# A change to a kernel

A Trainium2 kernel in Tile. Each change is traced through the code before it is run; then its result is given, and at the end why.

## The inputs

From the reference program:

~~~python
D_MODEL = 1024
BATCH = 1
SEQ = 2048
DEPTH = 1
GRID_W = 64
HEAD_DIM = 64
A_HEADS = D_MODEL // (2 * HEAD_DIM)
A_KV_HEADS = A_HEADS // 4
A_WINDOW = 128
A_BLOCK = 128
B_HEADS = D_MODEL // (2 * HEAD_DIM)
B_KH_MAX = 8
B_KW = 16
D_FF = 4 * D_MODEL
EPS = 1e-6
A_WIDTH = A_HEADS * HEAD_DIM
A_KV_WIDTH = A_KV_HEADS * HEAD_DIM
B_WIDTH = B_HEADS * HEAD_DIM
IN_WIDTH = A_WIDTH + 2 * A_KV_WIDTH + 3 * B_WIDTH + 2 * D_MODEL
kernel_name = "hybrid_window_gqa_natten_gated_encoder"
_drawn_inputs = setup_inputs
def setup_inputs(seed: int = 0) -> dict:
    key = jax.random.key(seed)
    ks = jax.random.split(key, 14)
    f32 = jnp.float32
    def nrm(k, shape, scale):
        return jax.random.normal(k, shape, f32) * scale
    return {
        "x": nrm(ks[0], (BATCH, SEQ, D_MODEL), 1.0),
        "norm_mix": 1.0 + nrm(ks[1], (DEPTH, D_MODEL), 0.02),
        "w_in": nrm(ks[2], (DEPTH, D_MODEL, IN_WIDTH), D_MODEL ** -0.5),
        "b_gate": nrm(ks[3], (DEPTH, 2 * D_MODEL), 0.01),
        "sink": nrm(ks[4], (DEPTH, A_HEADS), 0.5),
        "rpb": nrm(ks[5], (DEPTH, B_HEADS, 2 * B_KH_MAX - 1, 2 * B_KW - 1), 0.1),
        "w_proj_a": nrm(ks[6], (DEPTH, A_WIDTH, D_MODEL), A_WIDTH ** -0.5),
        "w_proj_b": nrm(ks[7], (DEPTH, B_WIDTH, D_MODEL), B_WIDTH ** -0.5),
        "w_out": nrm(ks[8], (DEPTH, D_MODEL, D_MODEL), D_MODEL ** -0.5),
        "norm_mlp": 1.0 + nrm(ks[9], (DEPTH, D_MODEL), 0.02),
        "w_up": nrm(ks[10], (DEPTH, D_MODEL, D_FF), D_MODEL ** -0.5),
        "w_down": nrm(ks[11], (DEPTH, D_FF, D_MODEL), D_FF ** -0.5),
        "norm_final": 1.0 + nrm(ks[12], (D_MODEL,), 0.02),
    }
def setup_inputs(seed=0):
    import zlib
    import numpy as np
    out = dict(_drawn_inputs(seed))
    spreads = {}
    factors = {'norm_mix': 8.0,
     'b_gate': 39.19,
     'sink': 8.0,
     'rpb': 6.998,
     'norm_mlp': 9.203,
     'norm_final': 8.252}
    for name, (base, spread) in spreads.items():
        noise = np.random.default_rng([zlib.crc32(name.encode()), seed]).standard_normal(out[name].shape)
        drawn = base * np.exp(spread * noise) if base else spread * noise
        out[name] = __import__('jax').numpy.asarray(drawn.astype(out[name].dtype))
    for name, factor in factors.items():
        out[name] = (out[name] * factor).astype(out[name].dtype)
    return out
~~~

## The kernel

This version passes the check below.

~~~python
from contextlib import ExitStack, nullcontext
import concourse.bass as bass
import concourse.tile as tile
from concourse import mybir
from concourse.masks import make_identity
from concourse._compat import with_exitstack
F32 = mybir.dt.float32
F32R = mybir.dt.float32r
AF = mybir.ActivationFunctionType
ALU = mybir.AluOpType
PSUM = bass.MemoryType.PSUM
DRAM = bass.MemoryType.DRAM
D = 1024
S = 2048
HD = 64
AH = 8
BH = 8
FF = 4096
EPS = 1e-6
P = 128
KC = D // P
NB = 4
BT = 512
ROWS = 32
GW = 64
NEG = -1.0e30
O_QA, O_KA, O_VA, O_QB, O_KB, O_VB, O_GA, O_GB = 0, 512, 640, 768, 1280, 1792, 2304, 3328
B_R0 = [0, 4, 12, 20]
B_NR = [12, 16, 16, 12]
B_C0 = [0, 8, 24, 40]
B_W = [24, 32, 32, 24]
B_USE = [(0, 1), (0, 2), (0, 2), (1, 2), (1, 2), (2, 2), (2, 2), (3, 1)]
T_ROWS = 26
T_RO = 12
T_COFF = [8, 8, 8, 15]
T_W = [24, 32, 32, 24]
JT = [0, 1, 1, 2]
IT = [0, 1, 1, 2]
def bias_layout():
    off, at = {}, 0
    start = []
    for j in (0, 1, 3):
        start.append(at)
        for i in (0, 1, 3):
            off[(JT[j], IT[i])] = at - start[-1]
            at += B_NR[i] * B_W[j]
        start.append(at)
    return off, start, at
def host_constants():
    import numpy as np
    q = np.arange(128)[:, None]
    k = np.arange(384)[None, :] - 128
    dist = np.abs(q - k)
    da = np.where(dist <= 128, -dist.astype(np.float32), np.float32(NEG)).astype(np.float32)
    off, start, total = bias_layout()
    mb = np.zeros((128, total), np.float32)
    at = 0
    for j in (0, 1, 3):
        for i in (0, 1, 3):
            r = 8 * i + np.arange(8)[::-1]
            c = 16 * j + np.arange(16)[::-1]
            kr = B_R0[i] + np.arange(B_NR[i])
            kc = B_C0[j] + np.arange(B_W[j])
            rs = np.clip(r - 4, 0, ROWS - 8)
            cs = np.clip(c - 8, 0, GW - 16)
            okr = (kr[None] >= rs[:, None]) & (kr[None] < rs[:, None] + 8)
            okc = (kc[None] >= cs[:, None]) & (kc[None] < cs[:, None] + 16)
            ok = okr[:, None, :, None] & okc[None, :, None, :]
            n = B_NR[i] * B_W[j]
            mb[:, at : at + n] = np.where(ok.reshape(128, n), np.float32(0), np.float32(NEG))
            at += n
    return da, mb
@with_exitstack
def encoder_layer(ctx, tc, x, norm_mix, w_in, b_gate, sink, rpb, w_pa, w_pb, w_out,
                  norm_mlp, w_up, w_down, norm_final, dist_a, mask_b, out):
    nc = tc.nc
    V, A, G, PE, SY = nc.vector, nc.scalar, nc.gpsimd, nc.tensor, nc.sync
    def pool(name, side=None, space=None, stack=None):
        kw = {"reuse_waits": "tile"} if space is not DRAM else {}
        if side:
            kw["side"] = side
        if space:
            kw["space"] = space
        return (stack or ctx).enter_context(tc.tile_pool(name=name, bufs=1, **kw))
    cp = pool("cp", side="left")
    wp = pool("wp", side="right")
    dp = pool("dp", space=DRAM)
    pp = pool("pp", space=PSUM)
    n_ps = [0]
    def psum(tag, bufs):
        n_ps[0] += 1
        return pp.tile([P, 512], F32, tag=tag, bufs=bufs, name=f"{tag}_{n_ps[0]}")
    n_t = [0]
    def T(pl, shape, dt, tag, bufs):
        n_t[0] += 1
        return pl.tile(shape, dt, tag=tag, bufs=bufs, name=f"{tag}_{n_t[0]}")
    ident = cp.tile([P, P], F32, name="ident")
    make_identity(nc, ident)
    g_mix = cp.tile([P, KC], F32, name="g_mix")
    g_mlp = cp.tile([P, KC], F32, name="g_mlp")
    bg = cp.tile([P, 16], F32, name="bg")
    sink_t = cp.tile([P, AH], F32, name="sink_t")
    power = cp.tile([P, 1], F32, name="power")
    G.memset(power, -0.5)
    warm = cp.tile([P, 1], F32, name="warm")
    G.memset(warm, 1.0)
    A.activation(warm, warm, AF.Square)
    def flipped(t):
        (step, n), _ = t.ap
        return bass.AP(t.tensor, t.offset + P - 1, [[step, n], [P, 4], [-16, 8], [-1, 16]])
    def bcast(ap1d, n):
        return bass.AP(ap1d.tensor, ap1d.offset, [[0, P], [1, n]])
    qs_a = [dp.tile([2, P, S], F32, name=f"qs_a{t}") for t in range(4)]
    qs_b = [dp.tile([2, P, S], F32, name=f"qs_b{t}") for t in range(4)]
    ks_a = dp.tile([2, P, S], F32, name="ks_a")
    ks_b = [dp.tile([2, P, S], F32, name=f"ks_b{t}") for t in range(4)]
    vs_a = dp.tile([S, 2, P], F32, name="vs_a")
    vs_b = dp.tile([S, BH, P], F32, name="vs_b")
    zg = [[dp.tile([2, D, BT], F32, name=f"zg{b}")] for b in range(NB)]
    y_a = [dp.tile([256, S], F32, name=f"y_a{g}") for g in range(2)]
    y_b = [dp.tile([P, S], F32, name=f"y_b{t}") for t in range(4)]
    x2d = [dp.tile([BT, D], F32, name=f"x2d{b}") for b in range(NB)]
    tabs = [dp.tile([BH, T_ROWS * w], F32, name=f"tab{n}") for n, w in enumerate((24, 32, 24))]
    pending = []
    def put(dst, src):
        pending.append((dst, src))
    def flush(keep=0):
        while len(pending) > keep:
            A.dma_start(*pending.pop(0))
    def split_weights(raw, hl):
        A.copy(hl[:, 0], raw)
        G.tensor_tensor(out=hl[:, 1], in0=raw, in1=hl[:, 0].bitcast(F32), op=ALU.subtract)
    def slice_of(parts, pl=wp):
        raw = T(wp, [P, KC, P], F32, "raw", 2)
        at = 0
        for ap, n in parts:
            SY.dma_start(raw[:, at : at + n, :], ap.rearrange("(k p) f -> p k f", p=P))
            at += n
        hl = T(pl, [P, 2, KC, P], F32R, "whl", 2 if pl is wp else 1)
        split_weights(raw, hl)
        return hl
    def cols(w, c, n=P):
        return w[:, c : c + n]
    def mm3(ps, lh, ll, rh, rl, first, last):
        PE.matmul(ps, lh, rh, start=first, stop=False)
        PE.matmul(ps, lh, rl, start=False, stop=False)
        PE.matmul(ps, ll, rh, start=False, stop=last)
    def feature_tile(ps, hl, pages):
        hi, lo = pages
        for k in range(KC):
            mm3(ps, hl[:, 0, k, :], hl[:, 1, k, :], hi[k // 4][:, k % 4, :], lo[k // 4][:, k % 4, :],
                k == 0, k == KC - 1)
    last_dma = [None]
    def load_tile(pl, tag, bufs, rows):
        t = T(pl, [P, D], F32, tag, bufs)
        last_dma[0] = SY.dma_start(t, rows).ins
        return t
    def rstd_of(pl, t):
        st = T(pl, [P, 4], F32, "st", 4)
        junk = T(pl, [P, 512], F32, "junk", 1)
        for n in range(2):
            A.activation(junk, t[:, n * 512 : (n + 1) * 512], AF.Square, accum_out=st[:, n : n + 1])
        r = st[:, 2 : 3]
        V.scalar_tensor_tensor(out=r, in0=st[:, 0:1], scalar=D * EPS, in1=st[:, 1:2], op0=ALU.add, op1=ALU.add)
        G.tensor_tensor(out=r, in0=r, in1=power, op=ALU.pow)
        return r
    def normalised(pl, tiles):
        for t in tiles:
            V.tensor_scalar(t, t, rstd_of(pl, t), float(D) ** 0.5, ALU.mult, ALU.mult)
    def transposed(tiles, gain, pages, banks):
        hi, lo = pages
        for k in range(KC):
            ps = psum(*banks[k % len(banks)])
            for t in range(4):
                PE.transpose(ps[:, t * P : (t + 1) * P], tiles[t][:, k * P : (k + 1) * P], ident)
            h, l = hi[k // 4][:, k % 4, :], lo[k // 4][:, k % 4, :]
            A.activation(h, ps, AF.Copy, scale=gain[:, k : k + 1])
            V.scalar_tensor_tensor(out=l, in0=ps, scalar=gain[:, k : k + 1], in1=h.bitcast(F32),
                                   op0=ALU.mult, op1=ALU.subtract)
    def pages_of(pl, tag, bufs):
        return ([T(pl, [P, 4, BT], F32R, tag, bufs) for _ in range(2)],
                [T(pl, [P, 4, BT], F32R, tag, bufs) for _ in range(2)])
    s_h1 = ExitStack()
    s_h0 = ExitStack()
    s_x = ExitStack()
    h1 = pool("h1", side="left", stack=s_h1)
    h0 = pool("h0", side="left", stack=s_h0)
    xp = pool("xp", side="left", stack=s_x)
    xf = x[0]
    hp = []
    def make_h(b):
        pg = pages_of(h1 if b else h0, "hT", 12 if b else 4)
        tiles = [load_tile(xp, "xin", 8, xf[b * BT + t * P : b * BT + (t + 1) * P]) for t in range(4)]
        if b == 0:
            with tc.issue_after(last_dma[0]), nc.allow_non_contiguous_dma(reason="small per-feature vectors"):
                SY.dma_start(g_mix, norm_mix[0].rearrange("(k p) -> p k", p=P))
                SY.dma_start(g_mlp, norm_mlp[0].rearrange("(k p) -> p k", p=P))
                SY.dma_start(bg, b_gate[0].rearrange("(k p) -> p k", p=P))
                SY.dma_start(sink_t, bcast(sink[0], AH))
        normalised(xp, tiles)
        transposed(tiles, g_mix, pg, (("pt", 2), ("s", 2), ("pt", 2), ("s", 2), ("av", 1)))
        hp.append(pg)
    def qk_tile(pl, col, dst, scale, tiled=False, whl=wp):
        hl = slice_of([(cols(w_in[0], col), KC)], whl)
        yield
        for b in range(NB):
            ps = psum("mm", 3)
            feature_tile(ps, hl, hp[b])
            th = T(wp, [P, BT], F32, "z", 2)
            tl = T(pl, [P, BT], F32, "el", 2)
            if tiled:
                pv = ps.rearrange("p (r j c) -> p j r c", r=8, j=4)
                hv, lv, hr, lr = (flipped(t) for t in (th, tl, th.bitcast(F32R), tl.bitcast(F32R)))
                A.copy(hr, pv)
                V.tensor_tensor(out=lr, in0=pv, in1=hv, op=ALU.subtract)
            else:
                A.activation(th.bitcast(F32R), ps, AF.Copy, scale=scale)
                V.scalar_tensor_tensor(out=tl.bitcast(F32R), in0=ps, scalar=scale, in1=th,
                                       op0=ALU.mult, op1=ALU.subtract)
            flush()
            for e in range(2):
                for z, t in enumerate((th, tl)):
                    put(dst[e, z * 64 : z * 64 + 64, b * BT : (b + 1) * BT], t[e * 64 : e * 64 + 64, :])
            yield
    def v_tile(pl, col, dst):
        hl = slice_of([(cols(w_in[0], col), KC)])
        yield
        for b in range(NB):
            ps = psum("mm", 3)
            feature_tile(ps, hl, hp[b])
            vt = T(wp, [P, BT], F32, "z", 2)
            A.copy(vt, ps)
            p2 = psum("mm", 3)
            for t in range(4):
                PE.transpose(p2[:, t * P : (t + 1) * P], vt[:, t * P : (t + 1) * P], ident)
            flush()
            v2 = T(pl, [P, 4, 2, 2, 64], F32, "v2", 1)
            p2v = p2.rearrange("p (t e d) -> p t e d", t=4, e=2)
            A.copy(v2[:, :, :, 0].bitcast(F32R), p2v)
            V.tensor_tensor(out=v2[:, :, :, 1].bitcast(F32R), in0=p2v, in1=v2[:, :, :, 0], op=ALU.subtract)
            put(dst[b * BT : (b + 1) * BT].rearrange("(t p) e d -> p t (e d)", p=P),
                v2.rearrange("p t e z d -> p t (e z d)"))
            yield
    make_h(0)
    first = [qk_tile(xp, O_KA, ks_a, 1.0), v_tile(xp, O_VA, vs_a), qk_tile(xp, O_QA, qs_a[0], 0.125, whl=xp)]
    for f in first:
        next(f)
    for b in range(NB):
        if b + 1 < NB:
            make_h(b + 1)
        for f in first:
            next(f, None)
    for f in first:
        next(f, None)
    flush()
    s_x.close()
    s_a = ExitStack()
    ap_ = pool("ap", side="left", stack=s_a)
    rp = rpb[0]
    for n, (w, lo_rel) in enumerate(((24, -8), (32, -8), (24, -15))):
        tb = T(ap_, [BH, T_ROWS, w], F32, "v2", 1)
        G.memset(tb, 0.0)
        ncol = min(w, 15 - lo_rel + 1)
        first = 15 + lo_rel
        SY.dma_start(tb[:, T_RO - 7 : T_RO + 8, 0:ncol], rp[:, :, first : first + ncol])
        SY.dma_start(tabs[n], tb.rearrange("h r w -> h (r w)"))
    dist = T(ap_, [P, 384], F32, "dist", 1)
    SY.dma_start(dist, dist_a)
    bias_a = [None] * 2
    def make_bias_a(g):
        t = T(ap_, [P, 4, 384], F32, "biasa", 1)
        for h in range(4):
            G.tensor_scalar(t[:, h], dist, 2.0 ** -(4 * g + h + 1), 1.0, ALU.mult, ALU.mult)
        bias_a[g] = t
    done = []
    def attn_a(g, i):
        c0, c1 = (1 if i == 0 else 0), (2 if i == 15 else 3)
        lo, hi = c0 * P, c1 * P
        n = hi - lo
        base = (i - 1) * P
        q = T(ap_, [P, 4, P], F32R, "qa", 2)
        for t in range(2):
            SY.dma_start(q[:, 2 * t : 2 * t + 2, :].bitcast(F32),
                         qs_a[2 * g + t][:, :, i * P : (i + 1) * P].rearrange("e p t -> p e t"))
        ka = T(ap_, [P, 2, 384], F32R, "ka", 2)
        SY.dma_start(ka[:, 0, lo:hi].bitcast(F32), ks_a[g, :, base + lo : base + hi])
        SY.dma_start(ka[0:64, 1, lo:hi].bitcast(F32), ks_a[g, 64:128, base + lo : base + hi])
        SY.dma_start(ka[64:128, 1, lo:hi].bitcast(F32), ks_a[g, 0:64, base + lo : base + hi])
        v = T(ap_, [P, 3, P], F32R, "va", 3)
        SY.dma_start(v[:, c0:c1, :].bitcast(F32),
                     vs_a[base + lo : base + hi, g, :].rearrange("(c p) d -> p c d", p=P))
        s = T(ap_, [P, 4, 384], F32, "sa", 3)
        st = T(ap_, [P, 5, 4], F32, "sta", 4)
        mx, nm, sm, es, ri = (st[:, k, :] for k in range(5))
        for h in range(4):
            ps = psum("s", 2)
            PE.matmul(ps[:, :n], q[:, h, :], ka[:, 0, lo:hi], start=True, stop=False)
            PE.matmul(ps[:, :n], q[:, h, :], ka[:, 1, lo:hi], start=False, stop=True)
            V.tensor_tensor_reduce(out=s[:, h, lo:hi], in0=ps[:, :n], in1=bias_a[g][:, h, lo:hi], scale=1.0,
                                   scalar=sink_t[:, 4 * g + h : 4 * g + h + 1], op0=ALU.add, op1=ALU.max,
                                   accum_out=mx[:, h : h + 1])
        V.tensor_scalar(nm, mx, -1.0, None, ALU.mult)
        V.tensor_tensor(out=es, in0=sink_t[:, 4 * g : 4 * g + 4], in1=nm, op=ALU.add)
        A.activation(es, es, AF.Exp)
        for h in range(4):
            A.activation(s[:, h, lo:hi], s[:, h, lo:hi], AF.Exp, bias=nm[:, h : h + 1], accum_out=sm[:, h : h + 1])
        V.tensor_tensor(out=sm, in0=sm, in1=es, op=ALU.add)
        V.reciprocal(ri, sm)
        for h in range(4):
            G.tensor_scalar(s[:, h, lo:hi], s[:, h, lo:hi], ri[:, h : h + 1], 1.0, ALU.mult, ALU.mult)
        yield
        po = psum("av", 1)
        for c in range(c0, c1):
            pt = psum("pt", 2)
            for h in range(4):
                PE.transpose(pt[:, h * P : (h + 1) * P], s[:, h, c * P : (c + 1) * P], ident)
            ph = T(ap_, [P, 512], F32R, "ph", 3)
            pl = T(ap_, [P, 512], F32R, "pl", 3)
            A.copy(ph, pt)
            V.tensor_tensor(out=pl, in0=pt, in1=ph.bitcast(F32), op=ALU.subtract)
            PE.matmul(po, v[:, c, :], ph, start=c == c0, stop=False)
            last = PE.matmul(po, v[:, c, :], pl, start=False, stop=c == c1 - 1).ins
        done.append(last)
        t = T(ap_, [64, 512], F32, "ya", 2)
        A.copy(t, po[64:128, :])
        V.tensor_tensor(out=t, in0=po[0:64, :], in1=t, op=ALU.add)
        flush()
        put(y_a[g].rearrange("(h d) t -> d h t", d=64)[:, :, i * P : (i + 1) * P],
            t.rearrange("d (h q) -> d h q", h=4))
    def chain(gens):
        now = None
        for g in gens:
            next(g)
            if now is not None:
                yield from now
            now = g
        yield from now
    def drive(units, ahead=1):
        live = []
        for u in units:
            next(u)
            live.append(u)
            if len(live) > ahead:
                next(live.pop(0), None)
        for u in live:
            next(u, None)
    def paced(filler, pieces, total, rest, lag):
        for n in pieces:
            at = n * 32 // (total - rest) - lag if n < total - rest else 31
            with tc.issue_after(done[at]) if at >= 0 else nullcontext():
                next(filler, None)
    def units_a(g):
        make_bias_a(g)
        for i in range(16):
            yield attn_a(g, i)
    for _ in chain([qk_tile(ap_, O_QA + P, qs_a[1], 0.125)]):
        pass
    flush()
    dense = [qk_tile(ap_, O_QA + 2 * P, qs_a[2], 0.125), qk_tile(ap_, O_QA + 3 * P, qs_a[3], 0.125)]
    for t in range(4):
        dense.append(qk_tile(ap_, O_QB + t * P, qs_b[t], 1.0, tiled=True))
        dense.append(qk_tile(ap_, O_KB + t * P, ks_b[t], 0.125))
    fill = chain(dense)
    drive(units_a(0))
    paced(fill, range(8), 40, 0, 3)
    flush()
    drive(units_a(1))
    last_a = done[-1]
    paced(fill, range(8, 40), 40, 0, 3)
    del done[:]
    flush()
    s_a.close()
    def gate_tile(f, blocks):
        hl = slice_of([(cols(w_in[0], O_GA + f * P), KC)])
        yield
        for b in blocks:
            ps = psum("mm", 3)
            feature_tile(ps, hl, hp[b])
            z = T(wp, [P, BT], F32, "z", 2)
            A.copy(z, ps)
            A.dma_start(zg[b][0][f // 8, (f % 8) * P : (f % 8 + 1) * P, :], z)
            yield
    gates_0 = chain(gate_tile(f, (0,)) for f in range(16))
    s_v = ExitStack()
    vp = pool("vp", side="left", stack=s_v)
    with tc.issue_after(last_a):
        for _ in range(4):
            next(gates_0)
    hl = T(vp, [P, 2, KC, BT], F32R, "whl", 1)
    for half in range(2):
        raw = T(vp, [P, 4, BT], F32, "raw", 2)
        SY.dma_start(raw, w_in[0][half * BT : half * BT + BT, O_VB : O_VB + BT].rearrange("(k p) f -> p k f", p=P))
        split_weights(raw, hl[:, :, 4 * half : 4 * half + 4])
    for tok in range(0, S, P):
        ps = psum("mm", 3)
        hi, lo = hp[tok // BT]
        at = slice(tok % BT, tok % BT + P)
        for k in range(KC):
            mm3(ps, hi[k // 4][:, k % 4, at], lo[k // 4][:, k % 4, at], hl[:, 0, k, :], hl[:, 1, k, :], k == 0, k == KC - 1)
        v2 = T(vp, [P, BH, 2, 64], F32, "v2", 2)
        pv = ps.rearrange("p (e d) -> p e d", e=BH)
        A.copy(v2[:, :, 0].bitcast(F32R), pv)
        V.tensor_tensor(out=v2[:, :, 1].bitcast(F32R), in0=pv, in1=v2[:, :, 0], op=ALU.subtract)
        flush()
        put(vs_b[tok : tok + P], v2.rearrange("p e z d -> p e (z d)"))
    flush()
    s_v.close()
    for _ in gates_0:
        pass
    s_h0.close()
    s_b = ExitStack()
    bp = pool("bp", side="left", stack=s_b)
    boff, bstart, btotal = bias_layout()
    masks = T(bp, [P, btotal], F32, "masks", 1)
    SY.dma_start(masks, mask_b)
    jstart = {0: bstart[0], 1: bstart[2], 2: bstart[4]}
    jlen = {0: bstart[1] - bstart[0], 1: bstart[3] - bstart[2], 2: bstart[5] - bstart[4]}
    def make_bias_b(h, jt):
        j = (0, 1, 3)[jt]
        w = B_W[j]
        t = T(bp, [P, 1280], F32, "biasb", 2)
        for i in (0, 1, 3):
            n = B_NR[i] * w
            o = boff[(jt, IT[i])]
            first = h * T_ROWS * w + (B_R0[i] - 8 * i - 7 + T_RO) * w + (B_C0[j] - 16 * j - 15 + T_COFF[j])
            src = bass.AP(tabs[jt].tensor, tabs[jt].offset + first, [[w, 8], [1, 16], [1, n]])
            SY.dma_start(t[:, o : o + n], src)
        G.tensor_tensor(out=t[:, : jlen[jt]], in0=t[:, : jlen[jt]],
                        in1=masks[:, jstart[jt] : jstart[jt] + jlen[jt]], op=ALU.add)
        return t
    def load_k(h):
        k = T(bp, [P, S], F32R, "kb", 2)
        SY.dma_start(k.bitcast(F32), ks_b[h // 2][h % 2])
        return k
    def attn_b(h, j, k, bias):
        e, t = h % 2, h // 2
        w, jt = B_W[j], JT[j]
        kp = 4 * w
        q = T(bp, [P, 2, 4, P], F32R, "qb", 3)
        qv = qs_b[t][e].rearrange("p (i j t) -> p i j t", i=4, j=4)[:, :, j, :]
        SY.dma_start(q[:, 0].bitcast(F32), qv)
        SY.dma_start(q[0:64, 1].bitcast(F32), qv[64:128])
        SY.dma_start(q[64:128, 1].bitcast(F32), qv[0:64])
        yield
        v = T(bp, [P, 8, P], F32R, "vb", 2)
        vsrc = vs_b.rearrange("(c r w) e d -> c r w e d", r=4, w=GW)
        for r in range(4):
            SY.dma_start(v[r * w : (r + 1) * w].bitcast(F32),
                         vsrc[:, r, B_C0[j] : B_C0[j] + w, h, :].rearrange("c w d -> w c d"))
        st = T(bp, [P, 4, 4], F32, "stb", 4)
        mx, nm, sm, ri = (st[:, n, :] for n in range(4))
        kv = k.rearrange("p (r c) -> p r c", c=GW)
        s = []
        for i in range(4):
            n = B_NR[i] * w
            ps = psum("s", 2)
            for z in range(2):
                PE.matmul(ps[:, :n], q[:, z, i, :], kv[:, B_R0[i] : B_R0[i] + B_NR[i], B_C0[j] : B_C0[j] + w],
                          start=z == 0, stop=z == 1)
            o = boff[(jt, IT[i])]
            si = T(bp, [P, 512], F32, "sb", 10)
            V.tensor_tensor_reduce(out=si[:, :n], in0=ps[:, :n], in1=bias[:, o : o + n], scale=1.0, scalar=-3.0e38,
                                   op0=ALU.add, op1=ALU.max, accum_out=mx[:, i : i + 1])
            s.append(si)
        V.tensor_scalar(nm, mx, -1.0, None, ALU.mult)
        for i in range(4):
            n = B_NR[i] * w
            A.activation(s[i][:, :n], s[i][:, :n], AF.Exp, bias=nm[:, i : i + 1], accum_out=sm[:, i : i + 1])
        V.reciprocal(ri, sm)
        for i in range(4):
            n = B_NR[i] * w
            G.tensor_scalar(s[i][:, :n], s[i][:, :n], ri[:, i : i + 1], 1.0, ALU.mult, ALU.mult)
        yield
        flush()
        po = psum("av", 1)
        first = True
        for pair in range(4):
            pt = psum("pt", 2)
            at, pieces = 0, []
            for c in (2 * pair, 2 * pair + 1):
                i0, ni = B_USE[c]
                for i in range(i0, i0 + ni):
                    rr = (4 * c - B_R0[i]) * w
                    PE.transpose(pt[:kp, at + (i - i0) * P : at + (i - i0 + 1) * P], s[i][:, rr : rr + kp], ident)
                pieces.append((c, i0, ni, at))
                at += ni * P
            ph = T(bp, [P, 512], F32R, "phb", 3)
            pl = T(bp, [P, 512], F32R, "plb", 3)
            A.copy(ph[:kp, :at], pt[:kp, :at])
            V.tensor_tensor(out=pl[:kp, :at], in0=pt[:kp, :at], in1=ph[:kp, :at].bitcast(F32), op=ALU.subtract)
            if pair == 0:
                pieces.reverse()
            for c, i0, ni, o in pieces:
                for z, src in enumerate((ph, pl)):
                    last = PE.matmul(po[:, i0 * P : (i0 + ni) * P], v[:kp, c, :],
                              src[:kp, o : o + ni * P], start=first, stop=(c == 7 and z == 1),
                              skip_group_check=True).ins
                    first = False
        done.append(last)
        y = T(bp, [64, BT], F32, "yb", 2)
        A.copy(y, po[64:128, :])
        V.tensor_tensor(out=y, in0=po[0:64, :], in1=y, op=ALU.add)
        put(y_b[t].rearrange("(e d) (i j t) -> e d i j t", e=2, i=4, j=4)[e, :, :, j, :],
            y.rearrange("d (i t) -> d i t", i=4))
    def all_b():
        for h in range(BH):
            k = load_k(h)
            for j in range(4):
                if j != 2:
                    bias = make_bias_b(h, JT[j])
                u = attn_b(h, j, k, bias)
                next(u)
                yield u
    def ahead_of(units, n):
        ready = []
        for u in units:
            ready.append(u)
            if len(ready) > n:
                yield ready.pop(0)
        yield from ready
    fill = chain(gate_tile(f, (1, 2, 3)) for f in range(16))
    drive(ahead_of(all_b(), 1))
    flush()
    s_b.close()
    pg_r = pool("pg_r", side="right")
    s_4 = ExitStack()
    p4 = pool("p4", side="right", stack=s_4)
    def load_y(b):
        yh, yl = [], []
        for n in range(2):
            h = T(pg_r, [P, 4, BT], F32R, "page", 4)
            l = T(pg_r, [P, 4, BT], F32R, "page", 4)
            for c in range(4):
                raw = T(p4, [P, BT], F32, "yraw", 2)
                src = (y_a[c // 2][(c % 2) * P : (c % 2 + 1) * P] if n == 0 else y_b[c])[:, b * BT : (b + 1) * BT]
                SY.dma_start(raw, src)
                hc, lc = h[:, c], l[:, c]
                if n == 1:
                    raw = flipped(raw)
                    hc, lc = (t.rearrange("p (r j c) -> p j r c", r=8, j=4) for t in (hc, lc))
                A.copy(hc, raw)
                V.tensor_tensor(out=lc, in0=raw, in1=hc.bitcast(F32), op=ALU.subtract)
            yh.append(h)
            yl.append(l)
        return yh, yl
    first_y = load_y(0)
    paced(fill, range(48), 48, 5, 4)
    s_h1.close()
    h2e = pool("h2e", side="left")
    s_wo = ExitStack()
    pwo = pool("pwo", side="left", stack=s_wo)
    wo = []
    def load_wo(n):
        rv = T(p4, [P, D], F32, "xr", 5)
        SY.dma_start(rv, w_out[0][n * P : (n + 1) * P, :])
        hl = T(pwo, [P, 2, D], F32R, "wo", 8)
        A.copy(hl[:, 0], rv)
        V.tensor_tensor(out=hl[:, 1], in0=rv, in1=hl[:, 0].bitcast(F32), op=ALU.subtract)
        wo.append(hl)
    def x2_tiles(pl, tag, bufs, b):
        return [load_tile(pl, tag, bufs, x2d[b][t * P : (t + 1) * P]) for t in range(4)]
    for b in range(NB):
        yh, yl = first_y if b == 0 else load_y(b)
        mh = T(p4, [P, KC, BT], F32R, "mh", 1)
        ml = T(p4, [P, KC, BT], F32R, "ml", 1)
        for f in range(8):
            hl = slice_of([(cols(w_pa[0], f * P), 4), (cols(w_pb[0], f * P), 4)])
            parts = []
            for n in range(2):
                ps = psum("mm" if n == 0 else "s", 3 if n == 0 else 2)
                for c in range(4):
                    mm3(ps, hl[:, 0, 4 * n + c, :], hl[:, 1, 4 * n + c, :], yh[n][:, c], yl[n][:, c], c == 0, c == 3)
                g = T(wp if n else p4, [P, BT], F32, "z", 2)
                SY.dma_start(g, zg[b][0][n, f * P : (f + 1) * P, :])
                A.activation(g, g, AF.Sigmoid, bias=bg[:, 8 * n + f : 8 * n + f + 1])
                V.tensor_tensor(out=g, in0=ps, in1=g, op=ALU.mult)
                parts.append(g)
            G.tensor_tensor(out=parts[0], in0=parts[0], in1=parts[1], op=ALU.add)
            A.copy(mh[:, f], parts[0])
            V.tensor_tensor(out=ml[:, f], in0=parts[0], in1=mh[:, f].bitcast(F32), op=ALU.subtract)
            if b == 0:
                load_wo(f)
        if b == NB - 1:
            tiles = x2_tiles(p4, "xr", 5, 1)
            normalised(p4, tiles)
            h2_second = pages_of(pg_r, "page", 4)
            transposed(tiles, g_mlp, h2_second, (("av", 1),))
        tiles = []
        for t in range(4):
            row0 = b * BT + t * P
            xt = load_tile(p4, "xr", 5, xf[row0 : row0 + P])
            for c in range(2):
                xc = xt[:, c * BT : (c + 1) * BT]
                ps = psum("pt", 2)
                for k in range(KC):
                    mm3(ps, mh[:, k, t * P : (t + 1) * P], ml[:, k, t * P : (t + 1) * P],
                        wo[k][:, 0, c * BT : (c + 1) * BT], wo[k][:, 1, c * BT : (c + 1) * BT], k == 0, k == KC - 1)
                V.tensor_tensor(out=xc, in0=ps, in1=xc, op=ALU.add)
            flush()
            put(x2d[b][t * P : (t + 1) * P], xt)
            tiles.append(xt)
        if b == 0:
            h2_first = pages_of(h2e, "h2e", 4)
            flush()
            normalised(p4, tiles)
            transposed(tiles, g_mlp, h2_first, (("av", 1),))
    flush()
    s_4.close()
    s_wo.close()
    mp = pool("mp", side="left")
    gf = mp.tile([P, D], F32, name="gf")
    SY.dma_start(gf, bcast(norm_final, D))
    G.tensor_scalar(gf, gf, float(D) ** 0.5, 1.0, ALU.mult, ALU.mult)
    def finish(m, acc):
        for t in range(8):
            r = rstd_of(mp, acc[t])
            row0 = (8 * m + t) * P
            for c in range(2):
                half = acc[t][:, c * BT : (c + 1) * BT]
                V.scalar_tensor_tensor(out=half, in0=half, scalar=r,
                                       in1=gf[:, c * BT : (c + 1) * BT], op0=ALU.mult, op1=ALU.mult)
                SY.dma_start(out[0, row0 : row0 + P, c * BT : (c + 1) * BT], half)
    GF = 2
    NG = FF // P // GF
    pages = [h2_first, h2_second]
    old = None
    for m in range(2):
        acc = []
        for grp in range(NG):
            last = grp == NG - 1
            ats, wds = [], []
            if last and m == 0:
                nxt = x2_tiles(mp, "xin", 8, 2)
                normalised(mp, nxt)
            for f in range(grp * GF, (grp + 1) * GF):
                hl = slice_of([(cols(w_up[0], f * P), KC)])
                raw = T(mp, [P, D], F32, "rawd", 2)
                SY.dma_start(raw, w_down[0][f * P : (f + 1) * P, :])
                wd = T(mp, [P, 2, D], F32R, "wd", 3)
                split_weights(raw, wd)
                at = T(mp, [P, 2, 2 * BT], F32R, "at", 3)
                for b in range(2):
                    ps = psum("mm", 3)
                    feature_tile(ps, hl, pages[b])
                    r = T(wp, [P, BT], F32, "z", 2)
                    A.activation(r, ps, AF.Relu)
                    V.tensor_tensor(out=r, in0=r, in1=r, op=ALU.mult)
                    A.copy(at[:, 0, b * BT : (b + 1) * BT], r)
                    G.tensor_tensor(out=at[:, 1, b * BT : (b + 1) * BT], in0=r,
                                    in1=at[:, 0, b * BT : (b + 1) * BT].bitcast(F32), op=ALU.subtract)
                ats.append(at)
                wds.append(wd)
            if grp == 0:
                if old is not None:
                    finish(0, old)
                acc = x2_tiles(mp, "acc", 8, 2 * m) + x2_tiles(mp, "acc", 8, 2 * m + 1)
            if last and m == 0:
                pages = []
                for b in (2, 3):
                    if b == 3:
                        nxt = x2_tiles(mp, "xin", 8, 3)
                        normalised(mp, nxt)
                    pages.append(pages_of(h2e, "h2e", 4) if b == 2 else pages_of(pg_r, "page", 4))
                    transposed(nxt, g_mlp, pages[-1], (("mm", 3),))
            for t in range(8):
                for c in range(2):
                    ps = psum("s" if c else "pt", 2)
                    for n in range(GF):
                        mm3(ps, ats[n][:, 0, t * P : (t + 1) * P], ats[n][:, 1, t * P : (t + 1) * P],
                            wds[n][:, 0, c * BT : (c + 1) * BT], wds[n][:, 1, c * BT : (c + 1) * BT],
                            n == 0, n == GF - 1)
                    half = acc[t][:, c * BT : (c + 1) * BT]
                    V.tensor_tensor(out=half, in0=ps, in1=half, op=ALU.add)
        old = acc
    finish(1, acc)
_INS = ["x", "norm_mix", "w_in", "b_gate", "sink", "rpb", "w_proj_a", "w_proj_b", "w_out",
        "norm_mlp", "w_up", "w_down", "norm_final"]
_OUTS = [((1, 2048, 1024), "float32")]
def kernel(**inputs):
    import numpy as _np
    import concourse.bacc as _bacc
    import concourse.tile as _tile
    from concourse import mybir as _mybir
    from concourse.bass_utils import run_bass_kernel_spmd as _run
    nc = _bacc.Bacc("TRN2", target_bir_lowering=False, num_devices=1, dynamic_dma_scratch_size=1024)
    arrays, args = {}, []
    named = [(n, _np.ascontiguousarray(inputs[n])) for n in _INS]
    named += list(zip(("dist_a", "mask_b"), host_constants()))
    for name, a in named:
        arrays[f"in_{name}_dram"] = a
        args.append(nc.dram_tensor(f"in_{name}_dram", a.shape, _mybir.dt.from_np(a.dtype), kind="ExternalInput").ap())
    for i, (shape, dtype) in enumerate(_OUTS):
        dt = _mybir.dt.from_np(_np.dtype(dtype))
        args.append(nc.dram_tensor(f"out_{i}_dram", shape, dt, kind="ExternalOutput").ap())
    with _tile.TileContext(nc, schedule_with_timeline_sim=True) as tc:
        encoder_layer(tc, *args)
    r = _run(nc, [arrays], core_ids=[0])
    got = tuple(r.results[0][f"out_{i}_dram"] for i in range(len(_OUTS)))
    return got[0]
~~~

## The check

Each version is built for the chip and then run in the instruction-level simulator with its race detector on. The run must end, and the outputs must be finite and agree with the reference within bounds. A version can fail by a data race, a semaphore race, a deadlock, NaN or inf, wrong values, a read of memory that it has not written, or a refusal by the build. The simulator fills memory that was never written with NaN and refuses most reads of bytes that still belong to an earlier tile. Tile gives a tile its slot at its first write; tiles of one tag take their slots in the order in which the code first writes them, while other ready work may be reordered; a deadlock over slots is found when the kernel is built.

## Change 1, to the kernel above

~~~diff
--- before.py
+++ after.py
@@ -83,9 +83,11 @@
             kw["space"] = space
         return (stack or ctx).enter_context(tc.tile_pool(name=name, bufs=1, **kw))
     cp = pool("cp", side="left")
-    wp = pool("wp", side="right")
+    s_w = ExitStack()
+    wp = pool("wp", side="right", stack=s_w)
     dp = pool("dp", space=DRAM)
-    pp = pool("pp", space=PSUM)
+    s_pp = ExitStack()
+    pp = pool("pp", space=PSUM, stack=s_pp)
     n_ps = [0]
     def psum(tag, bufs):
         n_ps[0] += 1
@@ -522,7 +524,8 @@
     drive(ahead_of(all_b(), 1))
     flush()
     s_b.close()
-    pg_r = pool("pg_r", side="right")
+    s_pg = ExitStack()
+    pg_r = pool("pg_r", side="right", stack=s_pg)
     s_4 = ExitStack()
     p4 = pool("p4", side="right", stack=s_4)
     def load_y(b):
@@ -546,7 +549,7 @@
     first_y = load_y(0)
     paced(fill, range(48), 48, 5, 4)
     s_h1.close()
-    h2e = pool("h2e", side="left")
+    h2d = [dp.tile([D, BT], F32, name=f"h2d{b}") for b in range(NB)]
     s_wo = ExitStack()
     pwo = pool("pwo", side="left", stack=s_wo)
     wo = []
@@ -580,11 +583,6 @@
             V.tensor_tensor(out=ml[:, f], in0=parts[0], in1=mh[:, f].bitcast(F32), op=ALU.subtract)
             if b == 0:
                 load_wo(f)
-        if b == NB - 1:
-            tiles = x2_tiles(p4, "xr", 5, 1)
-            normalised(p4, tiles)
-            h2_second = pages_of(pg_r, "page", 4)
-            transposed(tiles, g_mlp, h2_second, (("av", 1),))
         tiles = []
         for t in range(4):
             row0 = b * BT + t * P
@@ -599,80 +597,272 @@
             flush()
             put(x2d[b][t * P : (t + 1) * P], xt)
             tiles.append(xt)
-        if b == 0:
-            h2_first = pages_of(h2e, "h2e", 4)
-            flush()
-            normalised(p4, tiles)
-            transposed(tiles, g_mlp, h2_first, (("av", 1),))
+        flush()
+        normalised(p4, tiles)
+        for k in range(KC):
+            ps = psum("av", 1)
+            for t in range(4):
+                PE.transpose(ps[:, t * P : (t + 1) * P], tiles[t][:, k * P : (k + 1) * P], ident)
+            ht = T(pwo, [P, BT], F32, "h2s", 3)
+            A.activation(ht, ps, AF.Copy, scale=g_mlp[:, k : k + 1])
+            put(h2d[b][k * P : (k + 1) * P, :], ht)
+            flush(1)
     flush()
     s_4.close()
+    s_pg.close()
+    s_w.close()
     s_wo.close()
-    mp = pool("mp", side="left")
-    gf = mp.tile([P, D], F32, name="gf")
+    s_pp.close()
+    pm = pool("pm", space=PSUM)
+    def bank():
+        n_ps[0] += 1
+        return pm.tile([P, 512], F32, tag="b", bufs=8, name=f"b_{n_ps[0]}")
+    def add(eng, out, a, b, op=ALU.add):
+        eng.tensor_tensor(out=out, in0=a, in1=b, op=op)
+    def split(src, hi, lo, eng):
+        A.copy(hi, src)
+        eng.tensor_tensor(out=lo, in0=src, in1=hi.bitcast(F32), op=ALU.subtract)
+    def mm3s(ps, lh, ll, rh, rl, first, last):
+        PE.matmul(ps, lh, rh, start=first, stop=False, skip_group_check=True)
+        PE.matmul(ps, lh, rl, start=False, stop=False, skip_group_check=True)
+        PE.matmul(ps, ll, rh, start=False, stop=last, skip_group_check=True)
+    def halves(t):
+        return t[:, 0:2], t[:, 2:4]
+    ats = [None] + [[dp.tile([P, 2, BT], F32, name=f"at{n}_{k}") for k in range(16)] for n in range(1, 8)]
+    s_up = ExitStack()
+    up_ = pool("up", side="right", stack=s_up)
+    def rawpage():
+        return T(up_, [P, 4, BT], F32, "raw", 5)
+    def up_weights(q):
+        ws = []
+        for p in range(2):
+            w = rawpage()
+            SY.dma_start(w, w_up[0][p * BT : (p + 1) * BT, q * BT : (q + 1) * BT].rearrange("(k p) f -> p k f", p=P))
+            ws.append(w)
+        return ws
+    def up_left(ws):
+        a11, a21 = ws[0][:, :, 0:256], ws[0][:, :, 256:512]
+        a12, a22 = ws[1][:, :, 0:256], ws[1][:, :, 256:512]
+        out = {}
+        def parts(src, eng):
+            hl = T(up_, [P, 2, 4, 256], F32R, "whl", 4)
+            split(src, hl[:, 0], hl[:, 1], eng)
+            return hl
+        out[1] = parts(a11, V)
+        s1 = T(up_, [P, 4, 256], F32, "S", 2)
+        add(V, s1, a21, a22)
+        out[5] = parts(s1, V)
+        add(V, a21, a11, a21, ALU.subtract)
+        s2 = T(up_, [P, 4, 256], F32, "S", 2)
+        add(V, s2, a22, a21, ALU.subtract)
+        out[6] = parts(s2, V)
+        out[2] = parts(a12, V)
+        out[7] = parts(a21, V)
+        out[4] = parts(a22, G)
+        add(V, a12, a12, s2, ALU.subtract)
+        out[3] = parts(a12, G)
+        return out
+    def up_right(m):
+        right = {}
+        b = [[None, None], [None, None]]
+        for j, p in ((0, 0), (1, 0), (1, 1), (0, 1)):
+            b[p][j] = rawpage()
+            SY.dma_start(b[p][j], h2d[2 * m + j][p * BT : (p + 1) * BT, :].rearrange("(k p) t -> p k t", p=P))
+        b11, b12, b21, b22 = b[0][0], b[0][1], b[1][0], b[1][1]
+        def parts(n, src):
+            hi = T(up_, [P, 4, BT], F32R, "bh", 14)
+            lo = T(up_, [P, 4, BT], F32R, "bh", 14)
+            for s, h, l in zip(halves(src), halves(hi), halves(lo)):
+                split(s, h, l, V)
+            right[n] = (hi, lo)
+        def adds(out, a, c, op):
+            for o, x, y in zip(halves(out), halves(a), halves(c)):
+                add(V, o, x, y, op)
+        parts(1, b11)
+        t1 = rawpage()
+        adds(t1, b12, b11, ALU.subtract)
+        parts(5, t1)
+        adds(b12, b22, b12, ALU.subtract)
+        adds(b11, b12, b11, ALU.add)
+        parts(6, b11)
+        parts(2, b21)
+        parts(7, b12)
+        adds(b21, b21, b11, ALU.subtract)
+        parts(4, b21)
+        parts(3, b22)
+        return right
+    def up_tmp():
+        return T(up_, [P, BT], F32, "c", 11)
+    def squared(c, src=None):
+        A.activation(c, c if src is None else src, AF.Relu)
+        A.activation(c, c, AF.Square)
+    def up_quad(m, q, lf, right):
+        x, y, z = [None] * 2, [None] * 2, [None] * 2
+        c1, u2, c11, c22 = [None] * 2, [None] * 2, [None] * 2, [None] * 2
+        def keep(n, a, c):
+            SY.dma_start(ats[n][2 * q + a][:, m], c)
+        for n in (1, 5, 6, 2, 7, 4, 3):
+            hl, (rh, rl) = lf[n], right[n]
+            for a in range(2):
+                if n == 1:
+                    x[a] = bank()
+                elif n == 5:
+                    z[a] = bank()
+                elif n == 6:
+                    y[a] = bank()
+                ps = {1: x, 2: x, 5: z, 3: z, 6: y, 7: y, 4: y}[n][a]
+                at = slice(a * P, (a + 1) * P)
+                for k in range(4):
+                    mm3s(ps, hl[:, 0, k, at], hl[:, 1, k, at], rh[:, k], rl[:, k], k == 0 and n in (1, 5, 6), k == 3)
+                if n == 1:
+                    c1[a] = up_tmp()
+                    A.copy(c1[a], ps)
+                elif n == 6:
+                    u2[a] = up_tmp()
+                    add(V, u2[a], ps, c1[a])
+                elif n == 2:
+                    c11[a] = up_tmp()
+                    squared(c11[a], ps)
+                    keep(1, a, c11[a])
+                elif n == 7:
+                    c22[a] = up_tmp()
+                    add(V, c22[a], ps, c1[a])
+                    add(V, c22[a], z[a], c22[a])
+                    squared(c22[a])
+                    keep(4, a, c22[a])
+                elif n == 4:
+                    add(V, c1[a], ps, c1[a])
+                    squared(c1[a])
+                    keep(2, a, c1[a])
+                elif n == 3:
+                    a11, a12, a21, a22 = c11[a], c1[a], u2[a], c22[a]
+                    add(V, a21, ps, a21)
+                    squared(a21)
+                    s1, s2, s4 = up_tmp(), up_tmp(), up_tmp()
+                    add(V, s1, a21, a22)
+                    keep(5, a, s1)
+                    add(V, a21, a11, a21, ALU.subtract)
+                    keep(7, a, a21)
+                    add(V, s2, s1, a11, ALU.subtract)
+                    keep(6, a, s2)
+                    add(V, s4, a12, s2, ALU.subtract)
+                    keep(3, a, s4)
+    for m in range(2):
+        right = up_right(m)
+        ws = up_weights(0)
+        for q in range(8):
+            lf = up_left(ws)
+            if q < 7:
+                ws = up_weights(q + 1)
+            up_quad(m, q, lf, right)
+    s_up.close()
+    dq = pool("dq", side="right")
+    def left(n, k, part=None):
+        raw = T(dq, [P, 2, BT], F32, "da", 4)
+        hl = T(dq, [P, 2, 2, BT], F32R, "dah", 4)
+        use = slice(0, 2) if part is None else slice(part, part + 1)
+        SY.dma_start(raw[:, use], ats[n][k][:, use])
+        split(raw[:, use], hl[:, 0, use], hl[:, 1, use], V)
+        return hl
+    def w_block(k, p, j):
+        f = 4 * (k // 2) + 2 * p + k % 2
+        w = T(dq, [P, BT], F32, "dw", 8)
+        SY.dma_start(w, w_down[0][f * P : (f + 1) * P, j * BT : (j + 1) * BT])
+        return w
+    t2 = [None] * 16
+    def right_raw(n, k):
+        if n == 1:
+            b11 = w_block(k, 0, 0)
+            b12, b22 = w_block(k, 0, 1), w_block(k, 1, 1)
+            t2[k] = T(dq, [P, BT], F32, "t2", 16)
+            add(V, b12, b22, b12, ALU.subtract)
+            add(V, t2[k], b12, b11)
+            return b11
+        if n == 6:
+            return t2[k]
+        w = w_block(k, *{2: (1, 0), 7: (0, 0), 5: (1, 1), 3: (1, 1), 4: (1, 0)}[n])
+        if n == 7:
+            add(V, w, t2[k], w, ALU.subtract)
+        elif n in (5, 4):
+            add(V, w, w, t2[k], ALU.subtract)
+        return w
+    def right_(n, k):
+        hl = T(dq, [P, 2, BT], F32R, "dwh", 4)
+        split(right_raw(n, k), hl[:, 0], hl[:, 1], V)
+        return hl
+    def row_of(i, t):
+        return (t // 4) * 1024 + i * BT + (t % 4) * P
+    def add_x2(c, i, j, t):
+        r = row_of(i, t)
+        xt = T(dq, [P, BT], F32, "x2", 3)
+        SY.dma_start(xt, x2d[r // BT][r % BT : r % BT + P, j * BT : (j + 1) * BT])
+        add(V, c, c, xt)
+    gf = T(dq, [P, D], F32, "gf", 1)
     SY.dma_start(gf, bcast(norm_final, D))
     G.tensor_scalar(gf, gf, float(D) ** 0.5, 1.0, ALU.mult, ALU.mult)
-    def finish(m, acc):
-        for t in range(8):
-            r = rstd_of(mp, acc[t])
-            row0 = (8 * m + t) * P
-            for c in range(2):
-                half = acc[t][:, c * BT : (c + 1) * BT]
-                V.scalar_tensor_tensor(out=half, in0=half, scalar=r,
-                                       in1=gf[:, c * BT : (c + 1) * BT], op0=ALU.mult, op1=ALU.mult)
-                SY.dma_start(out[0, row0 : row0 + P, c * BT : (c + 1) * BT], half)
-    GF = 2
-    NG = FF // P // GF
-    pages = [h2_first, h2_second]
-    old = None
-    for m in range(2):
-        acc = []
-        for grp in range(NG):
-            last = grp == NG - 1
-            ats, wds = [], []
-            if last and m == 0:
-                nxt = x2_tiles(mp, "xin", 8, 2)
-                normalised(mp, nxt)
-            for f in range(grp * GF, (grp + 1) * GF):
-                hl = slice_of([(cols(w_up[0], f * P), KC)])
-                raw = T(mp, [P, D], F32, "rawd", 2)
-                SY.dma_start(raw, w_down[0][f * P : (f + 1) * P, :])
-                wd = T(mp, [P, 2, D], F32R, "wd", 3)
-                split_weights(raw, wd)
-                at = T(mp, [P, 2, 2 * BT], F32R, "at", 3)
-                for b in range(2):
-                    ps = psum("mm", 3)
-                    feature_tile(ps, hl, pages[b])
-                    r = T(wp, [P, BT], F32, "z", 2)
-                    A.activation(r, ps, AF.Relu)
-                    V.tensor_tensor(out=r, in0=r, in1=r, op=ALU.mult)
-                    A.copy(at[:, 0, b * BT : (b + 1) * BT], r)
-                    G.tensor_tensor(out=at[:, 1, b * BT : (b + 1) * BT], in0=r,
-                                    in1=at[:, 0, b * BT : (b + 1) * BT].bitcast(F32), op=ALU.subtract)
-                ats.append(at)
-                wds.append(wd)
-            if grp == 0:
-                if old is not None:
-                    finish(0, old)
-                acc = x2_tiles(mp, "acc", 8, 2 * m) + x2_tiles(mp, "acc", 8, 2 * m + 1)
-            if last and m == 0:
-                pages = []
-                for b in (2, 3):
-                    if b == 3:
-                        nxt = x2_tiles(mp, "xin", 8, 3)
-                        normalised(mp, nxt)
-                    pages.append(pages_of(h2e, "h2e", 4) if b == 2 else pages_of(pg_r, "page", 4))
-                    transposed(nxt, g_mlp, pages[-1], (("mm", 3),))
-            for t in range(8):
-                for c in range(2):
-                    ps = psum("s" if c else "pt", 2)
-                    for n in range(GF):
-                        mm3(ps, ats[n][:, 0, t * P : (t + 1) * P], ats[n][:, 1, t * P : (t + 1) * P],
-                            wds[n][:, 0, c * BT : (c + 1) * BT], wds[n][:, 1, c * BT : (c + 1) * BT],
-                            n == 0, n == GF - 1)
-                    half = acc[t][:, c * BT : (c + 1) * BT]
-                    V.tensor_tensor(out=half, in0=ps, in1=half, op=ALU.add)
-        old = acc
-    finish(1, acc)
+    sums = {}
+    def squares(c, i, j, t):
+        if (i, t) not in sums:
+            sums[i, t] = T(dq, [P, 4], F32, "st", 16)
+        junk = T(dq, [P, BT], F32, "junk", 2)
+        A.activation(junk, c, AF.Square, accum_out=sums[i, t][:, j : j + 1])
+    def finish(c, i, t):
+        st = sums[i, t]
+        r = st[:, 2 : 3]
+        V.scalar_tensor_tensor(out=r, in0=st[:, 0:1], scalar=D * EPS, in1=st[:, 1:2], op0=ALU.add, op1=ALU.add)
+        G.tensor_tensor(out=r, in0=r, in1=power, op=ALU.pow)
+        o = out[0, row_of(i, t) : row_of(i, t) + P]
+        late, early = 1 - i, i
+        V.scalar_tensor_tensor(out=c[late], in0=c[late], scalar=r, in1=gf[:, late * BT : (late + 1) * BT],
+                               op0=ALU.mult, op1=ALU.mult)
+        A.activation(c[early], c[early], AF.Copy, scale=r)
+        for j in range(2):
+            SY.dma_start(o[:, j * BT : (j + 1) * BT], c[j])
+    def early(c, i, t):
+        j = i
+        add_x2(c, i, j, t)
+        squares(c, i, j, t)
+        G.tensor_tensor(out=c, in0=c, in1=gf[:, j * BT : (j + 1) * BT], op=ALU.mult)
+    X, Y, Z, W = ([T(dq, [P, BT], F32, tag, 8) for _ in range(8)] for tag in "XYZW")
+    for n in (1, 6, 2, 7, 5, 3, 4):
+        for group in ((range(8),) if n != 4 else (range(4), range(4, 8))):
+            part = None if n != 4 else group[0] // 4
+            banks = {t: bank() for t in group}
+            for k in range(16):
+                lf, rt = left(n, k, part), right_(n, k)
+                for t in group:
+                    at = slice((t % 4) * P, (t % 4 + 1) * P)
+                    mm3s(banks[t], lf[:, 0, t // 4, at], lf[:, 1, t // 4, at], rt[:, 0], rt[:, 1], k == 0, k == 15)
+            for t in group:
+                ps = banks[t]
+                if n == 1:
+                    A.copy(X[t], ps)
+                elif n == 6:
+                    add(V, Y[t], ps, X[t])
+                elif n == 2:
+                    add(V, X[t], ps, X[t])
+                elif n == 7:
+                    add(V, Z[t], ps, Y[t])
+                elif n == 5:
+                    p5 = T(dq, [P, BT], F32, "p5", 3)
+                    A.copy(p5, ps)
+                    add(V, W[t], ps, Z[t])
+                    add(V, Y[t], p5, Y[t])
+                elif n == 3:
+                    add(V, Y[t], ps, Y[t])
+                    squares(Y[t], 0, 1, t)
+                    finish((X[t], Y[t]), 0, t)
+                else:
+                    add(V, Z[t], ps, Z[t])
+                    squares(Z[t], 1, 0, t)
+                    finish((Z[t], W[t]), 1, t)
+            for t in group:
+                if n == 2:
+                    early(X[t], 0, t)
+                elif n == 5:
+                    add_x2(Y[t], 0, 1, t)
+                    add_x2(Z[t], 1, 0, t)
+                    early(W[t], 1, t)
 _INS = ["x", "norm_mix", "w_in", "b_gate", "sink", "rpb", "w_proj_a", "w_proj_b", "w_out",
         "norm_mlp", "w_up", "w_down", "norm_final"]
 _OUTS = [((1, 2048, 1024), "float32")]
~~~

### Trace

1. The hunks in order.
 - `wp` and `pp` move to the closable stacks `s_w` and `s_pp`; `pg_r` moves to `s_pg`.
 - `h2e` goes; DRAM tiles `h2d[b]` [1024, 512] come.
 - The `b == NB - 1` block goes. Every block b now normalises, transposes through bank tag `av`, scales into `h2s` (3 slots) and stores to `h2d`.
 - `s_4`, `s_pg`, `s_w`, `s_wo` and `s_pp` close; `pm` opens with tag `b`, 8 banks.
 - The up projection becomes seven products per 2x2 block, with pool `up` and DRAM `ats[1..7][0..15]`.
 - The down projection is likewise seven products, with pool `dq`, then the final norm.

2. Does the pending queue lose or reorder a store? For each b, `put(x2d...)` then `flush()` precede `normalised(p4, tiles)`, so the in-place scaling follows the x2d store as a tracked write after read. Then `put(h2d...)` and `flush(1)` leave at most one `ht` pending, against 3 slots. The last one (b=3, k=7) goes out at `flush()` before `s_wo.close()`. `h2d[b]` row k*128+p holds feature k*128+p, all 8 k. Every byte is written before `up_right`.

3. Pool order. On the right, `wp`, `pg_r`, `p4` opened in that order and close in reverse. On the left `pwo` closes. Nothing below calls `slice_of`, `psum` or `T(wp, ...)`. `power` and `ident` are in `cp`, which stays open. PSUM: 8 tiles of 2 KiB is exactly 8 banks after `pp` closes.

4. Space. `up`: raw 5*8=40, whl 4*8=32, S 2*4=8, bh 14*8=112, c 11*2=22, so 214 KiB. `cp` adds under 1 KiB and the kernel asks for 1024 bytes of DMA scratch, about 216 KiB. The Trainium skill's SBUF page gives 224 KiB active, its 208 assuming a 16 KiB scratch. A cross-check is the unchanged window-attention phase: h1 96, h0 32, wp 28, ap about 63.6, so about 219.6 KiB before `cp`, which is larger. `dq`: 16+32+16+32+16+6+4+0.5+4+64+6 = 196.5 KiB. Both fit.

5. Up algebra, left. `a11` is rows k 0-511, f 0-255; `a21` the same rows, f 256-511; `a12`, `a22` come from ws[1]. As the stationary operand is transposed, these are A11, A21, A12, A22. `s1`=A21+A22; `a21` becomes A11-A21=S3; `s2`=A22-S3=A21+A22-A11=S2; `a12` becomes A12-S2=S4. `parts(a12)` for n=2 comes before that overwrite, and A21 itself is not needed later.

6. Up algebra, right. t1=B12-B11; b12 becomes B22-B12=T3; b11 becomes T3+B11=T2, after `parts(1, b11)`; b21 becomes B21-T2, after `parts(2, b21)`, so product 4 carries a flipped sign and must be added. All signs close against step 7.

7. PSUM sums in `up_quad`. Bank x: P1 with start, copied to c1, then P2 with start False gives C11. Bank y: P6 gives u2=P6+P1; plus P7; c22=y+c1+z=P6+P7+P1+P5=C22; plus P4; c1=y+c1=P1+P6+P7+P4=C21. Bank z: P5, read for c22, then P3; a21=z+u2=C12. Could a later start clear another group's bits? Each tile has its own bank and one start, at `k == 0 and n in (1, 5, 6)`. The mid-accumulation reads have ordering by Tile's dependencies; the PSUM page allows synchronised reads of partial sums. Each `add` has only one PSUM input.

8. Activation operands. Hidden is [f, token], used as lhsT, so the block with second f, first tokens (C21) is A12, and C12 is A21. The code says `a11, a12, a21, a22 = c11[a], c1[a], u2[a], c22[a]`, matching. Then S1=a21+a22, S3=a11-a21, S2=S1-a11, S4=a12-S2, stored at 5, 7, 6, 3; 1, 2, 4 hold A11, A12, A22. All seven have k=2q+a from 0 to 15 and both m. No gap.

9. Slots: can tag `c` lock? Fourteen tiles per quad, 11 slots. First trip: c1, u2, c11, c22 for both a are 8, then s1, s2, s4 for a=0 make 11. For a=1, all of a=0's seven tiles have had their last use, so three slots come free. A strict rotation would hand s2 the slot of c1[1], still needed by s4; Tile allocates slots from a free pool, so this closes on that rule.

10. Tag `whl`: seven tiles, four slots, all split in `up_left` before `up_quad` is emitted. The fifth (n=7) needs n=1's matmuls. Do those wait on ScalarE or VectorE work stuck behind the fifth? n=1, 5, 6 need whl 1, 5, 6 (slots 0-2), `right`, and banks x, z, y. Six banks per quad of eight; the earlier quad's readers stand ahead of this split. So PE proceeds, freeing slots in the order 1, 5, 6 that n=7, 4, 3 want. Middle trip q=3 is the same; at q=7 no prefetch follows.

11. Tags `raw` and `bh`: `up_right` holds 4+t1=5 of 5 raws, and ws(0) waits for their finish. In a middle trip ws(q) and ws(q+1) take 4. `bh` is exactly 14; at m=1 its order 1,5,6,2,7,4,3 equals the consumption order in quad 7. No cycle.

12. Down, right side: f=4*(k//2)+2p+k%2 equals 512q+256p+128a over 128, matching step 8. n=1 returns B11 and makes t2=B22-B12+B11. n=7: t2-B11=T3. n=5: B22-t2=B12-B11=T1. n=4: B21-t2. n=2: B21; n=3: B22. t2 has 16 slots for 16 k and is never overwritten.

13. Down sums. X=P1; Y=P6+X; X+=P2 (C11); Z=P7+Y; W=P5+Z (C22), then Y+=P5; the x2 additions to Y and Z come in the second loop, after W read Z. Y+=P3 (C12), Z+=P4 (C21). `row_of(i, t)` gives token block 2(t//4)+i, matching `h2d[2 * m + j]`. For n=4, `part` loads only half of `raw` and `hl`, and the matmul reads t//4 equal to that part, so no unwritten bytes. Eight banks serve eight t; the next n waits on their readers, emitted earlier.

14. Final norm. X and W get x2, squares, then the gf multiply before `finish`; Y and Z get x2, then squares in `finish`'s round. `st` columns 0 and 1 are both written before r; 16 tiles, 16 slots. For i=0, late=1 (Y), early=0 (X); for i=1, late=0 (Z), early=1 (W). Each half is scaled by gf once. `early` inside `finish` is local. GpSimd touches only SBUF. The p5 copy and the V read share a bank, which Tile serialises between engines.

15. Rounding: the hi/lo split stays three matmuls, with S and T kept in fp32 before splitting. One level of this scheme enlarges fp32 error by a small factor; the bound is not printed.

16. Weighing. No fault was found. The riskiest accesses are the `c` slots in step 9, closed by free-pool allocation, and `whl` in step 10, closed by `for n in (1, 5, 6, 2, 7, 4, 3)`. Small doubts remain over error growth and the scheduler's slot handling. The forecast is a pass.

Verdict before the run: it passes the check (chance of passing: 83 in 100).

### Result

The version passed the check. It also gave the right result on a Trainium2 chip.

## Why change 1 passed

A near version deadlocked:

~~~text
DeadlockException: Deadlock detected!
Tile whl_1806_15779 (needed by I-15780, InstTensorCopy from kernel.py::623) is waiting for a slot of tag 'whl' of pool 'up' (bufs=4); all of that tag's slots are held by whl_1801_15764, whl_1803_15770, whl_1804_15773, whl_1805_15776.
Tile raw_1786_15714 (needed by I-15715, InstTensorTensor from kernel.py::621) is waiting for a slot of tag 'raw' of pool 'up' (bufs=5); all of that tag's slots are held by raw_1765_15460, raw_1780_15700, raw_1781_15702, raw_1782_15704, raw_1783_15706.
If the tiles on a line above must be live at the same time, raise bufs= for their tag or give some of them another tag.
[cut]
~~~

From that version to this one:

~~~diff
--- before.py
+++ after.py
@@ -750,10 +750,9 @@
     for m in range(2):
         right = up_right(m)
-        if m == 0:
-            ws = up_weights(0)
+        ws = up_weights(0)
         for q in range(8):
             lf = up_left(ws)
-            if q < 7 or m == 0:
-                ws = up_weights((q + 1) % 8)
+            if q < 7:
+                ws = up_weights(q + 1)
             up_quad(m, q, lf, right)
     s_up.close()
~~~

The tightest place is the start of `up_right` at m=1. It needs five `raw` slots at once: four `h2d` pages and `t1`, which is written while all four pages are still to be read. `raw` has five. In this version `ws = up_weights(0)` comes after `up_right(m)` and `if q < 7` prefetches nothing at q=7, so no weight page for m=1 holds a slot.

The near version prefetched at q=7 of m=0. Counting tile names, the pages are `raw_1780` to `raw_1783`, `t1` is `raw_1786`, and the remaining holder `raw_1765` is `ws[1]`. `ws[1]` frees only after the splits for n=4 and n=3. The waiting `whl_1806` is n=4's; the holders `whl_1801`, `whl_1803`, `whl_1804`, `whl_1805` are n=5, 6, 2, 7. One of these four products must free a slot, but product 5's right operand comes from `parts(5, t1)`, and the `bh` tiles of 6, 2 and 7 take their slots after those of 5. So `t1` waits on `ws[1]`, that on n=4's `whl`, that on one of these four products, and all four on `t1`. The message names both waits; the link through the four products is read from the code.

The deciding rule is the message's: a tile cannot be written until a slot of its tag is released. With the new order `t1` at m=1 waits only on the weight pages of m=0's q=7, whose splits need nothing from the second `up_right`, and `whl` frees in the order 1, 5, 6.

The trace in hindsight. Steps 10 and 11 decided it: step 10 follows `whl` into `right`, and step 11 counts 4+1=5 of 5 `raw` with `ws(0)` behind them, the very count the near version breaks. Step 10 names `right` as a need without joining it to `raw`.

One overstatement, in step 11: "`ws(0)` waits for their finish". It needs only two of the five slots; `t1` frees after `parts(5, t1)` and `b12` after `parts(7, b12)`. The conclusion stands.

Step 9 rests on slots being taken from a free pool; the build passing is consistent with that. The doubts on error growth and on the scheduler's slots are settled: the check passed, and the chip gave the right result.

To carry over. When a weight prefetch is moved across the boundary of an outer loop, count its pages together with the next trip's set-up tiles of the same tag, and follow whether releasing those pages depends, through another tag, on that set-up.
